# A change to a kernel

A Trainium2 kernel in Tile for eight cores. Each change is traced through the code before it is run; then its result is given, and at the end why.

## The inputs

From the reference program:

~~~python
D_MODEL = 1024
BATCH = 1
SEQ = 256
DEPTH = 1
MLA_HEADS = 8
MLA_NOPE = 64
MLA_ROPE = 32
MLA_V = 64
Q_LORA = 256
KV_LORA = 128
ROPE_THETA = 10000.0
ATTN_Q_BLOCK = 128
MOBA_HEADS = 8
MOBA_HD = 64
MOBA_BLOCK = 256
MOBA_TOPK = 3
MOBA_Q_CHUNK = 16
D_FF = 2816
CONV_W = 3
MIX_W = MLA_HEADS * MLA_V + MOBA_HEADS * MOBA_HD
MOBA_W = MOBA_HEADS * MOBA_HD
IN_COLS = Q_LORA + KV_LORA + MLA_ROPE + 3 * MOBA_W
SPLITS = [Q_LORA, Q_LORA + KV_LORA, Q_LORA + KV_LORA + MLA_ROPE,
          Q_LORA + KV_LORA + MLA_ROPE + MOBA_W, Q_LORA + KV_LORA + MLA_ROPE + 2 * MOBA_W]
EPS = 1e-5
kernel_name = "hymba_mla_moba_deepnorm_convffn"
_first_inputs = setup_float32
_narrow_inputs = setup_float32
~~~

The reference program's inputs, by name, type and shape, before any split over the cores:

~~~text
x: bfloat16 [1, 256, 1024]
w_in: bfloat16 [1, 1024, 1952]
q_norm_g: bfloat16 [1, 256]
w_uq: bfloat16 [1, 256, 768]
kv_norm_g: bfloat16 [1, 128]
w_ukv: bfloat16 [1, 128, 1024]
w_o: bfloat16 [1, 1024, 1024]
ln1_g: bfloat16 [1, 1024]
ln1_b: bfloat16 [1, 1024]
w_up: bfloat16 [1, 1024, 5632]
conv_w: bfloat16 [1, 3, 5632]
conv_b: bfloat16 [1, 5632]
w_down: bfloat16 [1, 2816, 1024]
ln2_g: bfloat16 [1, 1024]
ln2_b: bfloat16 [1, 1024]
~~~

## The kernel

This version passes the check below.

~~~python
import numpy as np
import ml_dtypes
import concourse.bass as bass
import concourse.tile as tile
from concourse import mybir
BF = mybir.dt.bfloat16
F32 = mybir.dt.float32
F32R = mybir.dt.float32r
ALU = mybir.AluOpType
ACTF = mybir.ActivationFunctionType
AX = mybir.AxisListType
NPBF = ml_dtypes.bfloat16
NEG = -1e30
ALPHA = float(2.0 ** 0.25)
EPS = 1e-5
def input_shard_spec():
    ax = ("core_a", "core_b", "hbm")
    return {
        "w_uq": (None, None, ax),
        "w_ukv": (None, None, ax),
        "w_down": (None, ax, None),
    }
def _tables():
    half = 16
    inv = (10000.0 ** (-np.arange(half, dtype=np.float32) / half)).astype(np.float32)
    ang = np.arange(256, dtype=np.float32)[:, None] * inv[None, :]
    cos, sin = np.cos(ang).T, np.sin(ang).T
    cc = np.concatenate([cos, cos], 0)
    ss = np.concatenate([-sin, sin], 0)
    scale = 96.0 ** -0.5
    p = np.arange(128)
    rope = np.zeros((128, 512), np.float32)
    rope[:, 0:256] = np.concatenate([np.full((64, 256), scale), cc * scale, ss * scale], 0)
    rope[0:64, 256:512] = np.concatenate([cc, ss], 0)
    perm = np.zeros((128, 536), np.float32)
    for j in range(4):
        perm[:, 128 * j:128 * j + 128] = p[:, None] == 32 * j + p[None, :] % 32
    perm[0, 512 + 2] = 1024 * EPS
    b = np.zeros((128, 192), np.float32)
    for s in range(2):
        b[p, 32 * s + 16 * s + p % 16] = 1.0
    for r in range(64):
        b[r, 64 + 64 + r % 32] = 1.0
        b[r, 64 + 96 + r % 32] = 1.0
    sel = np.zeros((4, 128), np.float32)
    for j in range(4):
        sel[j, 32 * j:32 * j + 32] = 1.0
    q = np.arange(128)[:, None]
    k = np.arange(128)[None, :]
    al = np.zeros((8, 128, 512), np.float32)
    for h in range(8):
        slope = 2.0 ** (-(h + 1))
        al[h, :, 128:256] = np.where(k <= q, 0.0, NEG)
        al[h, :, 256:384] = -slope * (128 + q - k)
        al[h, :, 384:512] = np.where(k <= q, -slope * (q - k), NEG)
    return rope, perm, b.astype(NPBF), sel.astype(NPBF), al.astype(NPBF)
def kernel(tc, ins, outs):
    nc = tc.nc
    rope_np, perm_np, btab_np, sel_np, al_np = _tables()
    d_rope = nc.inline_tensor(rope_np, name="c_rope")
    d_perm = nc.inline_tensor(perm_np, name="c_perm")
    d_b = nc.inline_tensor(btab_np, name="c_btab")
    d_sel = nc.inline_tensor(sel_np, name="c_sel")
    d_al = nc.inline_tensor(al_np, name="c_alibi")
    x, w_in, w_o = ins["x"], ins["w_in"], ins["w_o"]
    w_up, w_dn = ins["w_up"], ins["w_down"]
    out = outs[0]
    groups = [list(range(8))]
    with (
        tc.sbuf_pool(name="sb", bufs=1) as sb,
        tc.psum_pool(name="psp", bufs=8) as psp,
        nc.allow_non_contiguous_dma(reason="small parameter vectors"),
    ):
        def ps(shape, dt=F32):
            return psp.tile(shape, dt, tag="ps", name="ps")
        def st(shape, dt, name):
            return sb.tile(shape, dt, name=name)
        x_sb = st([128, 2, 1024], BF, "x_sb")
        wc = st([128, 8, 416], BF, "wc")
        wqkv = st([128, 8, 192], BF, "wqkv")
        wuq_r = st([128, 2, 96], BF, "wuq_r")
        wukv = st([128, 128], BF, "wukv")
        xr = x[0].rearrange("(h p) d -> p h d", p=128)
        wir = w_in[0].rearrange("(k p) c -> p k c", p=128)
        for h in range(2):
            nc.sync.dma_start(x_sb[:, h, :], xr[:, h, :])
        for hk in range(2):
            nc.scalar.dma_start(wc[:, 4 * hk:4 * hk + 4, :], wir[:, 4 * hk:4 * hk + 4, 0:416])
        nc.scalar.dma_start(wuq_r[:], ins["w_uq"][0].rearrange("(k p) c -> p k c", p=128))
        nc.scalar.dma_start(wukv[:], ins["w_ukv"][0])
        pid = nc.sync.partition_id()
        for i in range(3):
            nc.sync.dma_start(wqkv[:, :, 64 * i:64 * i + 64], wir[:, :, bass.ds(416 + 512 * i + pid * 64, 64)])
        qg = st([128, 2], BF, "qg")
        kvg = st([128, 1], BF, "kvg")
        nc.gpsimd.dma_start(qg[:], ins["q_norm_g"][0].rearrange("(k p) -> p k", p=128))
        nc.gpsimd.dma_start(kvg[:], ins["kv_norm_g"][0].rearrange("(k p) -> p k", p=128))
        btab = st([128, 192], BF, "btab")
        rope = st([128, 512], F32, "rope")
        alb = st([128, 2, 256], BF, "alb")
        nc.sync.dma_start(rope[:], d_rope[:, :])
        nc.sync.dma_start(btab[:], d_b[:, :])
        nc.sync.dma_start(alb[:], d_al[bass.ds(pid, 1)].rearrange("o p (a c) -> p (o a) c", a=2))
        xl = st([128, 256], BF, "xl")
        for j in range(4):
            nc.sync.dma_start(xl[32 * j:32 * j + 32, :], x[0, bass.ds(pid * 32, 32), 256 * j:256 * j + 256])
        wo = st([128, 8, 1024], BF, "wo")
        for hh in range(2):
            nc.sync.dma_start(
                wo[64 * hh:64 * hh + 64, :, :],
                w_o[0, 512 * hh:512 * hh + 512, :].rearrange("(r p) c -> p r c", p=64),
            )
        perm = st([128, 536], F32, "perm")
        nc.sync.dma_start(perm[:], d_perm[:, :])
        sel = st([4, 128], BF, "sel")
        nc.sync.dma_start(sel[:], d_sel[:, :])
        gbr = st([4, 4, 256], BF, "gbr")
        for i, n in enumerate(("ln1_g", "ln1_b", "ln2_g", "ln2_b")):
            nc.sync.dma_start(gbr[:, i, :], ins[n][0].rearrange("(j c) -> j c", j=4))
        crow = st([8, 352], BF, "crow")
        for i in range(2):
            nc.sync.dma_start(crow[4 * i:4 * i + 3, :], ins["conv_w"][0, :, bass.ds(2816 * i + pid * 352, 352)])
            nc.sync.dma_start(crow[4 * i + 3:4 * i + 4, :], ins["conv_b"][:, bass.ds(2816 * i + pid * 352, 352)])
        wup = st([128, 8, 704], BF, "wup")
        wur = w_up[0].rearrange("(k p) c -> p k c", p=128)
        for i in range(2):
            nc.sync.dma_start(wup[:, :, 352 * i:352 * i + 352], wur[:, :, bass.ds(2816 * i + pid * 352, 352)])
        wdn = st([128, 3, 1024], BF, "wdn")
        nc.sync.dma_start(wdn[:, 0:2, :], w_dn[0, 0:256, :].rearrange("(m p) c -> p m c", p=128))
        nc.sync.dma_start(wdn[0:96, 2, :], w_dn[0, 256:352, :])
        idf = st([128, 128], F32, "idf")
        nc.gpsimd.memset(idf[:], 1.0)
        nc.gpsimd.affine_select(
            out=idf[:], in_=idf[:], compare_op=ALU.is_equal, fill=0.0, base=0, pattern=[[-1, 128]], channel_multiplier=1)
        ident = st([128, 128], BF, "ident")
        nc.vector.tensor_copy(ident[:], idf[:])
        idr = st([128, 128], F32R, "idr")
        nc.vector.tensor_copy(idr[:], idf[:])
        okv = st([128, 2], BF, "okv")
        nc.vector.memset(okv[:, 0:1], 1.0 / 128)
        nc.vector.memset(okv[:, 1:2], 1.0 / 256)
        nhalf = st([128, 2], F32, "nhalf")
        nc.vector.memset(nhalf[:], -0.5)
        warm = st([128, 1], F32, "warm")
        nc.scalar.activation(warm[:], nhalf[:, 0:1], ACTF.Exp)
        a2a = st([128, 8, 32], BF, "a2a")
        x1g = st([128, 8, 8, 32], BF, "x1g")
        rs = st([128, 2, 1024], BF, "rs")
        fin = st([128, 8, 256], BF, "fin")
        with tc.collective(
            replica_groups=groups,
            shared_outs=[a2a[:], x1g[:], rs[:], fin[:]],
            sems=4,
        ) as cc:
            xT = st([128, 8, 256], BF, "xT")
            for g in range(2):
                tp = [ps([128, 2, 256], BF) for _ in range(2)]
                for kk in range(4):
                    k = 4 * g + kk
                    for h in range(2):
                        nc.tensor.transpose(
                            tp[kk // 2][:, kk % 2, 128 * h:128 * h + 128], x_sb[:, h, 128 * k:128 * k + 128], ident[:])
                nc.vector.tensor_copy(xT[:, 4 * g:4 * g + 2, :], tp[0][:])
                nc.scalar.copy(xT[:, 4 * g + 2:4 * g + 4, :], tp[1][:])
            wkr = st([128, 8, 64], BF, "wkr")
            nc.gpsimd.tensor_copy(wkr[:, :, 0:32], wc[:, :, 384:416])
            nc.gpsimd.tensor_copy(wkr[:, :, 32:48], wc[:, :, 400:416])
            nc.gpsimd.tensor_copy(wkr[:, :, 48:64], wc[:, :, 384:400])
            wuq = st([128, 2, 128], F32R, "wuq")
            for k in range(2):
                g1 = qg[:, k:k + 1]
                nc.vector.tensor_scalar(wuq[:, k, 0:96], wuq_r[:, k, :], g1, None, ALU.mult)
                nc.vector.tensor_scalar(wuq[:, k, 96:112], wuq_r[:, k, 80:96], g1, None, ALU.mult)
                nc.vector.tensor_scalar(wuq[:, k, 112:128], wuq_r[:, k, 64:80], g1, None, ALU.mult)
            wuk = st([128, 256], F32R, "wuk")
            nc.vector.tensor_scalar(wuk[:, 0:64], wukv[:, 0:64], kvg[:], None, ALU.mult)
            nc.vector.tensor_scalar(wuk[:, 64:128], wukv[:, 0:64], 0.0, None, ALU.mult)
            wuv = st([128, 64], BF, "wuv")
            nc.vector.tensor_scalar(wuv[:], wukv[:, 64:128], kvg[:], None, ALU.mult)
            dup = st([64, 128], F32R, "dup")
            nc.vector.tensor_copy(dup[:], btab[0:64, 64:192])
            def proj(dst, lhs):
                for k in range(8):
                    nc.tensor.matmul(dst, lhs(k), xT[:, k, :], start=k == 0, stop=k == 7)
            p_kv = ps([128, 256])
            proj(p_kv[:], lambda k: wc[:, k, 256:384])
            ckv = st([128, 256], F32R, "ckv")
            nc.vector.tensor_copy(ckv[:], p_kv[:])
            ckvb = st([128, 256], BF, "ckvb")
            sq_kv = st([128, 256], BF, "sq_kv")
            nc.scalar.activation(sq_kv[:], ckv[:].bitcast(F32), ACTF.Square)
            nc.gpsimd.tensor_copy(ckvb[:], ckv[:].bitcast(F32))
            cq = st([128, 2, 256], F32R, "cq")
            sq_q = st([128, 2, 256], BF, "sq_q")
            for i in range(2):
                t = ps([128, 256])
                proj(t[:], lambda k: wc[:, k, 128 * i:128 * i + 128])
                nc.vector.tensor_copy(cq[:, i, :], t[:])
                nc.scalar.activation(sq_q[:, i, :], cq[:, i, :].bitcast(F32), ACTF.Square)
            p_kr = ps([64, 256])
            proj(p_kr[:], lambda k: wkr[:, k, :])
            ukr = st([64, 256], F32R, "ukr")
            nc.vector.tensor_tensor(ukr[:], p_kr[:], rope[0:64, 256:512], ALU.mult)
            rstd = st([128, 4], F32, "rstd")
            p_ms = ps([128, 2])
            for h in range(2):
                nc.tensor.matmul(p_ms[:, h:h + 1], sq_kv[:, 128 * h:128 * h + 128], okv[:, 0:1], start=True, stop=True)
            nc.vector.tensor_scalar(rstd[:, 0:2], p_ms[:], EPS, None, ALU.add)
            nc.gpsimd.tensor_tensor(rstd[:, 0:2], rstd[:, 0:2], nhalf[:], ALU.pow)
            rkr = st([128, 2], F32R, "rkr")
            nc.gpsimd.tensor_copy(rkr[:], rstd[:, 0:2])
            p_rk = ps([128, 256])
            for h in range(2):
                nc.tensor.matmul(p_rk[:, 128 * h:128 * h + 128], rkr[:, h:h + 1].to_broadcast([128, 128]), idr[:], start=True, stop=True)
            p_k = ps([128, 256])
            nc.tensor.matmul(p_k[:], wuk[:, 0:128], ckv[:], start=True, stop=False)
            nc.tensor.matmul(p_k[:], dup[:], ukr[:], start=False, stop=True)
            kraw = st([64, 256], F32, "kraw")
            nc.scalar.copy(kraw[:], p_k[0:64, :])
            kT1 = st([128, 256], F32R, "kT1")
            nc.scalar.copy(kT1[64:128, :], p_k[64:128, :])
            nc.vector.tensor_tensor(kT1[0:64, :], kraw[:], p_rk[0:64, :], ALU.mult)
            p_q = ps([128, 256])
            for i in range(2):
                nc.tensor.matmul(p_q[:], wuq[:, i, :], cq[:, i, :], start=i == 0, stop=i == 1)
            qT1 = st([128, 256], F32R, "qT1")
            nc.vector.tensor_tensor(qT1[:], p_q[:], rope[:, 0:256], ALU.mult)
            p_mq = ps([128, 2])
            for h in range(2):
                for i in range(2):
                    nc.tensor.matmul(p_mq[:, h:h + 1], sq_q[:, i, 128 * h:128 * h + 128], okv[:, 1:2], start=i == 0, stop=i == 1)
            nc.vector.tensor_scalar(rstd[:, 2:4], p_mq[:], EPS, None, ALU.add)
            nc.gpsimd.tensor_tensor(rstd[:, 2:4], rstd[:, 2:4], nhalf[:], ALU.pow)
            p_qk = ps([128, 256])
            proj(p_qk[:], lambda k: wqkv[:, k, 0:128])
            qT2 = st([64, 256], BF, "qT2")
            kT2 = st([64, 256], BF, "kT2")
            nc.vector.tensor_scalar(qT2[:], p_qk[0:64, :], 0.125, None, ALU.mult)
            nc.scalar.copy(kT2[:], p_qk[64:128, :])
            p_v = ps([128, 4, 64])
            for h in range(2):
                for k in range(8):
                    nc.tensor.matmul(p_v[:, h, :], xT[:, k, 128 * h:128 * h + 128], wqkv[:, k, 128:192], start=k == 0, stop=k == 7)
            for h in range(2):
                nc.tensor.matmul(p_v[:, 2 + h, :], ckvb[:, 128 * h:128 * h + 128], wuv[:], start=True, stop=True)
            v_sb = st([128, 4, 64], BF, "v_sb")
            nc.scalar.copy(v_sb[:, 0:2, :], p_v[:, 0:2, :])
            for h in range(2):
                nc.vector.tensor_scalar(v_sb[:, 2 + h, :], p_v[:, 2 + h, :], rstd[:, h:h + 1], None, ALU.mult)
            p_o = [ps([128, 128]) for _ in range(2)]
            oT = st([128, 256], BF, "oT")
            for t in (1, 0):
                nk = 128 * (t + 1)
                s = ps([128, 2, nk])
                nc.tensor.matmul(s[:], ident[:], alb[:, :, 256 - nk:256], start=True, stop=False, skip_group_check=True)
                qs = slice(128 * t, 128 * t + 128)
                nc.tensor.matmul(s[:, 1, :], qT2[:, qs], kT2[:, 0:nk], start=False, stop=True, skip_group_check=True)
                nc.tensor.matmul(s[:, 0, :], qT1[:, qs], kT1[:, 0:nk], start=False, stop=True, skip_group_check=True)
                nm = st([128, 2], F32, f"nm{t}")
                nc.vector.tensor_reduce(nm[:], s[:], AX.X, ALU.max, negate=True)
                nc.vector.tensor_scalar(nm[:, 0:1], nm[:, 0:1], rstd[:, 2 + t:3 + t], None, ALU.mult)
                pr = st([128, 2, nk], BF, f"pr{t}")
                rsum = st([128, 2], F32, f"rsum{t}")
                nc.scalar.activation(pr[:, 1, :], s[:, 1, :], ACTF.Exp, bias=nm[:, 1:2], accum_out=rsum[:, 1:2])
                nc.scalar.activation(
                    pr[:, 0, :], s[:, 0, :], ACTF.Exp, bias=nm[:, 0:1], scale=rstd[:, 2 + t:3 + t], accum_out=rsum[:, 0:1])
                nc.vector.reciprocal(rsum[:], rsum[:])
                for h in (1, 0):
                    nc.vector.tensor_scalar(pr[:, h, :], pr[:, h, :], rsum[:, h:h + 1], None, ALU.mult)
                pT = st([128, 2, t + 1, 128], BF, f"pT{t}")
                for h in (1, 0):
                    tp = ps([128, t + 1, 128], BF)
                    for kt in range(t + 1):
                        nc.tensor.transpose(tp[:, kt, :], pr[:, h, 128 * kt:128 * kt + 128], ident[:])
                    if h:
                        nc.scalar.copy(pT[:, h], tp[:])
                    else:
                        nc.vector.tensor_copy(pT[:, h], tp[:])
                    for kt in range(t + 1):
                        v = v_sb[:, 2 + kt, :] if h == 0 else v_sb[:, kt, :]
                        nc.tensor.matmul(p_o[t][64 * h:64 * h + 64, :], v, pT[:, h, kt, :], start=kt == 0, stop=kt == t)
                nc.vector.tensor_copy(oT[:, qs], p_o[t][:])
            nc.scalar.activation(warm[:], nhalf[:, 0:1], ACTF.Silu)
            inc = cc.remote_dma_broadcast_einops(
                a2a[:], oT[:].rearrange("p (s t) -> p s t", s=8), remote_sem=cc.sems[0], rearrange="R p S t -> S p R t")
            cc.wait_inc(cc.sems[0], inc, acquire=[a2a[:]])
            gb = st([128, 4, 256], F32, "gb")
            for i in range(2):
                t = ps([128, 2, 256])
                nc.tensor.matmul(t[:], sel[:], gbr[:, 2 * i:2 * i + 2, :], start=True, stop=True)
                nc.scalar.copy(gb[:, 2 * i:2 * i + 2, :], t[:])
            taps = st([128, 3, 8], F32, "taps")
            t = ps([128, 3, 8], BF)
            for m in range(3):
                w = 128 if m < 2 else 96
                nc.tensor.transpose(t[0:w, m, :], crow[:, 128 * m:128 * m + w], ident[0:8, 0:8])
            nc.vector.tensor_copy(taps[:, 0:2, :], t[:, 0:2, :])
            nc.vector.tensor_copy(taps[0:96, 2, :], t[0:96, 2, :])
            def layer_norm(p_in, gi, dst, nm):
                bst = st([128, 6], F32, "bst" + nm)
                nc.vector.bn_stats(bst[:], p_in)
                p_st = ps([128, 4, 6])
                nc.tensor.matmul(p_st[:].rearrange("p j s -> p (j s)"), ones1[:], perm[0:1, 512:536], start=True, stop=False, skip_group_check=True)
                for j in range(4):
                    nc.tensor.matmul(p_st[:, j, :], perm[:, 128 * j:128 * j + 128], bst[:], start=False, stop=True, skip_group_check=True)
                mv = st([128, 2], F32, "mv" + nm)
                nc.vector.bn_aggr(mv[:], p_st[:].rearrange("p j s -> p (j s)"))
                rs_ = st([128, 1], F32, "rs_" + nm)
                nc.gpsimd.tensor_tensor(rs_[:], mv[:, 1:2], nhalf[:, 0:1], ALU.pow)
                t1 = st([128, 256], F32, "t1" + nm)
                nc.vector.scalar_tensor_tensor(t1[:], p_in, mv[:, 0:1], gb[:, gi, :], ALU.subtract, ALU.mult)
                nc.vector.scalar_tensor_tensor(dst, t1[:], rs_[:], gb[:, gi + 1, :], ALU.mult, ALU.add)
            ones1 = st([1, 128], F32, "ones1")
            nc.vector.memset(ones1[:], 1.0)
            xa = st([128, 256], F32R, "xa")
            nc.gpsimd.tensor_scalar(xa[:], xl[:], ALPHA, None, ALU.mult)
            p_mix = ps([128, 256])
            nc.tensor.matmul(p_mix[:], idr[:], xa[:], start=True, stop=False, skip_group_check=True)
            for r in range(8):
                for j in range(4):
                    nc.tensor.matmul(
                        p_mix[32 * j:32 * j + 32, :], a2a[:, r, :], wo[:, r, 256 * j:256 * j + 256],
                        start=False, stop=r == 7, tile_position=(0, 32 * j), skip_group_check=True)
            x1l = st([128, 256], BF, "x1l")
            layer_norm(p_mix[:], 0, x1l[:], "1")
            tp = ps([128, 2, 128], BF)
            for c in range(2):
                nc.tensor.transpose(tp[:, c, :], x1l[:, 128 * c:128 * c + 128], ident[:])
            x1T = st([128, 8, 32], BF, "x1T")
            nc.vector.tensor_copy(x1T[:].rearrange("p (j c) t -> p c j t", c=2), tp[:].rearrange("p c (j t) -> p c j t", j=4))
            inc = cc.remote_dma_broadcast_einops(
                x1g[:], x1T[:], remote_sem=cc.sems[1], repeat="R p k t -> S p R k t")
            cc.wait_inc(cc.sems[1], inc, acquire=[x1g[:]])
            xa2 = st([128, 256], F32R, "xa2")
            nc.gpsimd.tensor_scalar(xa2[:], x1l[:], ALPHA, None, ALU.mult)
            act = st([128, 3, 256], BF, "act")
            for m in range(3):
                w = 128 if m < 2 else 96
                ys = []
                for i in range(2):
                    hp = ps([128, 256])
                    c0 = 352 * i + 128 * m
                    for k in range(8):
                        nc.tensor.matmul(hp[0:w, :], wup[:, k, c0:c0 + w], x1g[:, :, k, :], start=k == 0, stop=k == 7)
                    y = st([128, 256], F32, f"y{i}{m}")
                    tap = lambda q: taps[0:w, m, 4 * i + q:4 * i + q + 1]
                    nc.scalar.activation(y[0:w, :], hp[0:w, :], ACTF.Identity, bias=tap(3), scale=tap(2))
                    nc.vector.scalar_tensor_tensor(y[0:w, 1:256], hp[0:w, 0:255], tap(1), y[0:w, 1:256], ALU.mult, ALU.add)
                    nc.vector.scalar_tensor_tensor(y[0:w, 2:256], hp[0:w, 0:254], tap(0), y[0:w, 2:256], ALU.mult, ALU.add)
                    ys.append(y)
                sg = st([128, 256], F32, f"sg{m}")
                nc.scalar.activation(sg[0:w, :], ys[0][0:w, :], ACTF.Silu)
                nc.vector.tensor_tensor(
                    act[0:w, m, :].rearrange("p (b s a) -> p s b a", b=2, s=8),
                    sg[0:w, :].rearrange("p (s b a) -> p s b a", b=2, s=8),
                    ys[1][0:w, :].rearrange("p (s b a) -> p s b a", b=2, s=8), ALU.mult)
            part = st([128, 2, 1024], BF, "part")
            for b in range(2):
                for n in range(2):
                    dp = ps([128, 512])
                    for m in range(3):
                        w = 128 if m < 2 else 96
                        nc.tensor.matmul(dp[:], act[0:w, m, 128 * b:128 * b + 128], wdn[0:w, m, 512 * n:512 * n + 512], start=m == 0, stop=m == 2)
                    if n == 0:
                        nc.vector.tensor_copy(part[:, b, 512 * n:512 * n + 512], dp[:])
                    else:
                        nc.scalar.copy(part[:, b, 512 * n:512 * n + 512], dp[:])
            inc = cc.remote_dma_broadcast_einops(
                rs[:], part[:], remote_sem=cc.sems[2], rearrange="R (S a) b c -> S (R a) b c")
            cc.wait_inc(cc.sems[2], inc, acquire=[rs[:]])
            p_dn = ps([128, 256])
            nc.tensor.matmul(p_dn[:], idr[:], xa2[:], start=True, stop=False, skip_group_check=True)
            for b in range(2):
                for j in range(4):
                    nc.tensor.matmul(
                        p_dn[32 * j:32 * j + 32, :], btab[:, 32 * b:32 * b + 32], rs[:, b, 256 * j:256 * j + 256],
                        start=False, stop=b == 1, tile_position=(0, 32 * j), skip_group_check=True)
            yl = st([128, 256], BF, "yl")
            layer_norm(p_dn[:], 2, yl[:], "2")
            inc = cc.remote_dma_broadcast_einops(
                fin[:], yl[:], remote_sem=cc.sems[3], repeat="R p f -> S p R f")
            cc.wait_inc(cc.sems[3], inc, acquire=[fin[:]])
        ov = out[0].rearrange("(r t) (j c) -> j t r c", t=32, j=4)
        for j in range(4):
            (nc.sync if j % 2 == 0 else nc.scalar).dma_start(ov[j], fin[32 * j:32 * j + 32, :, :])
~~~

## The check

Each version is built for the chip and then run in the instruction-level simulator with its race detector on. The run must end, and the outputs must be finite and agree with the reference within bounds. A version can fail by a data race, a semaphore race, a deadlock, NaN or inf, wrong values, a read of memory that it has not written, or a refusal by the build. The simulator fills memory that was never written with NaN and refuses most reads of bytes that still belong to an earlier tile. Tile gives a tile its slot at its first write; tiles of one tag take their slots in the order in which the code first writes them, while other ready work may be reordered; a deadlock over slots is found when the kernel is built.

## Change 1, to the kernel above

~~~diff
--- before.py
+++ after.py
@@ -89,8 +89,7 @@
         nc.scalar.dma_start(wuq_r[:], ins["w_uq"][0].rearrange("(k p) c -> p k c", p=128))
         nc.scalar.dma_start(wukv[:], ins["w_ukv"][0])
         pid = nc.sync.partition_id()
-        for i in range(3):
-            nc.sync.dma_start(wqkv[:, :, 64 * i:64 * i + 64], wir[:, :, bass.ds(416 + 512 * i + pid * 64, 64)])
+        nc.sync.dma_start(wqkv[:].rearrange("p k (i c) -> p k i c", i=3), w_in[0, :, 416:].rearrange("(k p) (i c) -> p k i c", p=128, i=3)[:, :, :, bass.ds(pid * 64, 64)])
         qg = st([128, 2], BF, "qg")
         kvg = st([128, 1], BF, "kvg")
         nc.gpsimd.dma_start(qg[:], ins["q_norm_g"][0].rearrange("(k p) -> p k", p=128))
@@ -102,8 +101,9 @@
         nc.sync.dma_start(btab[:], d_b[:, :])
         nc.sync.dma_start(alb[:], d_al[bass.ds(pid, 1)].rearrange("o p (a c) -> p (o a) c", a=2))
         xl = st([128, 256], BF, "xl")
-        for j in range(4):
-            nc.sync.dma_start(xl[32 * j:32 * j + 32, :], x[0, bass.ds(pid * 32, 32), 256 * j:256 * j + 256])
+        nc.sync.dma_start(xl[:].rearrange("(j t) c -> j t c", t=32), x[0, bass.ds(pid * 32, 32), :].rearrange("t (j c) -> j t c", j=4))
+        gbt = st([128, 256], BF, "gbt")
+        nc.sync.dma_start(gbt[:].rearrange("(j t) c -> j t c", t=32), ins["ln1_g"][0].rearrange("(j o c) -> j o c", j=4, o=1).to_broadcast([4, 32, 256]))
         wo = st([128, 8, 1024], BF, "wo")
         for hh in range(2):
             nc.sync.dma_start(
@@ -205,8 +205,7 @@
             p_ms = ps([128, 2])
             for h in range(2):
                 nc.tensor.matmul(p_ms[:, h:h + 1], sq_kv[:, 128 * h:128 * h + 128], okv[:, 0:1], start=True, stop=True)
-            nc.vector.tensor_scalar(rstd[:, 0:2], p_ms[:], EPS, None, ALU.add)
-            nc.gpsimd.tensor_tensor(rstd[:, 0:2], rstd[:, 0:2], nhalf[:], ALU.pow)
+            nc.gpsimd.tensor_scalar(rstd[:, 0:2], p_ms[:], EPS, -0.5, ALU.add, ALU.pow)
             rkr = st([128, 2], F32R, "rkr")
             nc.gpsimd.tensor_copy(rkr[:], rstd[:, 0:2])
             p_rk = ps([128, 256])
~~~

### Trace

1. The diff, hunk by hunk.
   - Hunk 1: three loads into `wqkv` become one, with destination view `p k (i c) -> p k i c` and a source cut from `w_in[0, :, 416:]`.
   - Hunk 2a: four loads into `xl` become one, through `xl[:].rearrange("(j t) c -> j t c", t=32)`.
   - Hunk 2b: a new tile `gbt` [128, 256] BF is loaded from `ln1_g` with a broadcast over 32.
   - Hunk 3: the vector add of EPS and the gpsimd pow on `rstd[:, 0:2]` become one `nc.gpsimd.tensor_scalar` whose input is `p_ms[:]`.

2. Hunk 1, source indices. IN_COLS = 256+128+32+3*512 = 1952, so `416:` leaves 1536 columns. Split with i=3, this gives c = 512. `bass.ds(pid * 64, 64)` then picks columns 416 + 512*i + pid*64, the removed expression. At i=0, pid=0 the columns are 416..479. At i=1, pid=3 they are 1120..1183. At i=2, pid=7 they are 416+1024+448 = 1888..1951, the last column of the matrix.

3. Hunk 1, destination. `wqkv` is [128, 8, 192] and the view is [128, 8, 3, 64]; the source is also [128, 8, 3, 64]. Partitions come from dim 0 alone. Element (p,k,i,c) lands at column 64*i+c, where `wqkv[:, k, 0:128]` and `wqkv[:, k, 128:192]` expect q, k and v. The last dim is contiguous on both sides, in runs of 64 elements. Descriptors: 128*8*3 = 3072 runs over 16 engines, 192 each, far from 65,535. The values match the old ones.

4. Hunk 2a, source. `x[0, bass.ds(pid * 32, 32), :]` is [32, 1024], viewed as j t c = [4, 32, 256]; element (j,t,c) is token pid*32+t, column 256*j+c. The removed loop put the same element at partition 32*j+t, so the logical mapping is equal.

5. Hunk 2a, destination. Does the access pattern keep partitions in dim 0? After the rearrange, dim 0 is j with a step of 32 partitions and dim 1 is t with a step of one partition. The Trainium skill's DMA rules say that an SBUF-side pattern whose non-leading dim steps whole partitions builds and runs but mis-addresses on the chip: the partition is taken from dim 0 and later steps are applied inside that row. The exemption is a destination walked through a shape register, and this destination is static. On silicon t=1 would therefore land past the 512-byte row of `xl` in partition 32*j, over later bytes. Whether the simulator reads the pattern flat is not shown by the printed lines. This stands as a possible fault: `xl` feeds `xa`, then `p_mix`.

6. Hunk 2b. The `ln1_g` view is [4, 1, 256], broadcast to [4, 32, 256]; a source may repeat. The destination has the same split partition form as step 5. No printed line reads `gbt`, since `layer_norm` uses `gb[:, gi, :]`, so its values matter to nothing. A misplaced write could still hit neighbouring bytes, as in step 5. The growth is 512 bytes per partition, small.

7. Hunk 3, operands. `p_ms = ps([128, 2])` comes from `psp`, which is `tc.psum_pool(name="psp", bufs=8)`, so `p_ms` lies in PSUM. It is filled by the two `nc.tensor.matmul(p_ms[:, h:h + 1], ...)`. The new line `nc.gpsimd.tensor_scalar(rstd[:, 0:2], p_ms[:], EPS, -0.5, ALU.add, ALU.pow)` gives that tile to GpSimd as its input.

8. Is a PSUM input legal for GpSimd? The Trainium skill's PSUM page says that GpSimd has neither read nor write access to PSUM, and that an instruction there with a PSUM operand fails the back end's verifier. The engine is named outright rather than left to `nc.any`, so nothing can reroute it. The removed pair respected this: the vector engine moved `p_ms` into `rstd` in SBUF, and only then did gpsimd work on `rstd`. The untouched q path still does so with `p_mq`. Other gpsimd compute calls printed take SBUF tiles: `wkr` from `wc`, `ckvb` from `ckv`, `rkr` from `rstd`, `xa` from `xl`, `xa2` from `x1l`, `rs_` from `mv`.

9. Hunk 3, arithmetic. (ms + EPS)^(-0.5) is what the two old instructions computed, so the values would be right if the instruction were allowed. The readers `rkr` and the `v_sb` scaling follow through ordinary tile dependencies, and no explicit wait went away with the removed line.

10. Weighing. The illegal PSUM operand is present on every schedule and is met while the kernel is built. The split-partition destination of `xl` stands beside it as a possible fault. Hunk 1 is sound in its indices. The forecast is a refusal by the build at the gpsimd read of `p_ms`.

Verdict before the run: the build refuses it (chance of passing: 3 in 100).

### Result

The version was refused by the build.

~~~text
AssertionError: tensor_scalar on nc.gpsimd: op0=add and op1=pow must each be one of bypass, add, subtract, mult, max, min, is_equal, is_gt, is_ge, is_le, is_lt, the Pool engine's TENSOR_SCALAR op set (neuron-cc: NCC_IXCG966 "Instruction engine check failed (Pool)"; a bit-vector op pair is a Vector-engine-only form there, NCC_IBIR766). not_equal and the bit-vector ops run on nc.vector.tensor_scalar; divide, pow, mod and abs_max on neither engine's tensor_scalar
~~~

## Why change 1 failed

Another version passed the same check. Against the failing version:

~~~diff
--- before.py
+++ after.py
@@ -89,7 +89,8 @@
         nc.scalar.dma_start(wuq_r[:], ins["w_uq"][0].rearrange("(k p) c -> p k c", p=128))
         nc.scalar.dma_start(wukv[:], ins["w_ukv"][0])
         pid = nc.sync.partition_id()
-        nc.sync.dma_start(wqkv[:].rearrange("p k (i c) -> p k i c", i=3), w_in[0, :, 416:].rearrange("(k p) (i c) -> p k i c", p=128, i=3)[:, :, :, bass.ds(pid * 64, 64)])
+        for i in range(3):
+            nc.sync.dma_start(wqkv[:, :, 64 * i:64 * i + 64], wir[:, :, bass.ds(416 + 512 * i + pid * 64, 64)])
         qg = st([128, 2], BF, "qg")
         kvg = st([128, 1], BF, "kvg")
         nc.gpsimd.dma_start(qg[:], ins["q_norm_g"][0].rearrange("(k p) -> p k", p=128))
@@ -101,9 +102,9 @@
         nc.sync.dma_start(btab[:], d_b[:, :])
         nc.sync.dma_start(alb[:], d_al[bass.ds(pid, 1)].rearrange("o p (a c) -> p (o a) c", a=2))
         xl = st([128, 256], BF, "xl")
-        nc.sync.dma_start(xl[:].rearrange("(j t) c -> j t c", t=32), x[0, bass.ds(pid * 32, 32), :].rearrange("t (j c) -> j t c", j=4))
+        nc.sync.dma_start(xl[:], x[0, bass.ds(pid * 32, 32), :].rearrange("t (j c) -> j t c", j=4))
         gbt = st([128, 256], BF, "gbt")
-        nc.sync.dma_start(gbt[:].rearrange("(j t) c -> j t c", t=32), ins["ln1_g"][0].rearrange("(j o c) -> j o c", j=4, o=1).to_broadcast([4, 32, 256]))
+        nc.sync.dma_start(gbt[:], ins["ln1_g"][0].rearrange("(j o c) -> j o c", j=4, o=1).to_broadcast([4, 32, 256]))
         wo = st([128, 8, 1024], BF, "wo")
         for hh in range(2):
             nc.sync.dma_start(
@@ -205,7 +206,7 @@
             p_ms = ps([128, 2])
             for h in range(2):
                 nc.tensor.matmul(p_ms[:, h:h + 1], sq_kv[:, 128 * h:128 * h + 128], okv[:, 0:1], start=True, stop=True)
-            nc.gpsimd.tensor_scalar(rstd[:, 0:2], p_ms[:], EPS, -0.5, ALU.add, ALU.pow)
+            nc.vector.tensor_scalar(rstd[:, 0:2], p_ms[:], EPS, None, ALU.add); nc.gpsimd.tensor_tensor(rstd[:, 0:2], rstd[:, 0:2], nhalf[:], ALU.pow)
             rkr = st([128, 2], F32R, "rkr")
             nc.gpsimd.tensor_copy(rkr[:], rstd[:, 0:2])
             p_rk = ps([128, 256])
~~~

The line `nc.gpsimd.tensor_scalar(rstd[:, 0:2], p_ms[:], EPS, -0.5, ALU.add, ALU.pow)` fuses an add and a power into one Pool tensor_scalar. The message checks both ops against the Pool engine's TENSOR_SCALAR set. `ALU.add` is in that set and `ALU.pow` is not, so the assertion stops the build at this call. The message adds that pow is accepted by neither engine's tensor_scalar, so naming `nc.vector` in the same fused form would have been refused as well. The deciding rule comes from the message.

The same call breaks a second rule, this one from the Trainium skill's PSUM page: GpSimd cannot access PSUM, and `p_ms` comes from `tc.psum_pool`. The message does not mention this, so whether it would have been refused on its own is not run.

The repair restores two instructions. `nc.vector.tensor_scalar(rstd[:, 0:2], p_ms[:], EPS, None, ALU.add)` reads PSUM on an engine that may. Then `nc.gpsimd.tensor_tensor(rstd[:, 0:2], rstd[:, 0:2], nhalf[:], ALU.pow)` raises an SBUF tile to the -0.5 held in `nhalf`, through tensor_tensor. This computes the same (ms + EPS)^(-0.5) and removes both faults of this call.

On a chip. The build refuses this version, so no program exists and nothing reaches a chip.

The trace in hindsight. The forecast was right, but by another cause than the one reported. Steps 7 and 8 settled on the PSUM operand `p_ms`, a true second illegality of the same call. Step 9 checked only the arithmetic and never asked whether tensor_scalar may take `ALU.pow`.

Step 10 is false where it says "a refusal by the build at the gpsimd read of `p_ms`": the reported refusal is over the op pair add and pow.

Step 5's doubt about the split partition view of `xl`, and step 6's about `gbt`, stay open: the message does not mention them. The passing version lacks that view, writing plain `xl[:]` and `gbt[:]`. It also goes back to three loads into `wqkv`, so the "Hunk 1 is sound" of step 10 is not tested by either run.

To carry over. When two instructions are fused into one tensor_scalar on another engine, check each op against that engine's set for that instruction form, as well as the memory of each operand. That `ALU.pow` is accepted in a gpsimd tensor_tensor does not make it legal in tensor_scalar.
